# A change to a kernel

A Trainium2 kernel in Tile. Each change is traced through the code before it is run; then its result is given, and at the end why.

## The inputs

From the reference program:

~~~python
D_MODEL = 1024
BATCH = 1
SEQ = 1024
DEPTH = 2
N_EVEN = (DEPTH + 1) // 2
N_ODD = DEPTH // 2
ALPHA = (2.0 * DEPTH) ** 0.25
BETA = (8.0 * DEPTH) ** -0.25
LN_EPS = 1e-5
CONV_DIM = D_MODEL // 2
CONV_WIDTH = 31
SGU_DIM = D_MODEL // 2
SGU_GROUPS = 4
SGU_GROUP_DIM = SGU_DIM // SGU_GROUPS
CHUNK = 128
AB_IN = 2 * CONV_DIM + 2 * SGU_DIM
AB_MIX = CONV_DIM + SGU_DIM
RWKV_HEAD = 64
RWKV_HEADS = D_MODEL // RWKV_HEAD
DECAY_LORA = 64
AAA_LORA = 64
GATE_LORA = 128
GN_EPS = 64e-5
FFN_HIDDEN = -(-8 * D_MODEL // (3 * 256)) * 256
kernel_name = 'hybrid_conv_sgu_rwkv7_deepnorm'
~~~

The reference program's inputs, by name, type and shape:

~~~text
x: float32 [1, 1024, 1024]
ab_w_in: float32 [1, 1024, 2048]
ab_b_in: float32 [1, 2048]
conv_w: float32 [1, 31, 1, 512]
conv_b: float32 [1, 512]
conv_norm_g: float32 [1, 512]
conv_norm_b: float32 [1, 512]
sgu_norm_g: float32 [1, 512]
sgu_norm_b: float32 [1, 512]
sgu_w: float32 [1, 4, 128, 128]
sgu_b: float32 [1, 4, 128]
ab_w_out: float32 [1, 1024, 1024]
ab_b_out: float32 [1, 1024]
rwkv_mu: float32 [1, 6, 1024]
rwkv_w_rkv: float32 [1, 3, 1024, 1024]
rwkv_w0: float32 [1, 1024]
rwkv_w_w1: float32 [1, 1024, 64]
rwkv_w_w2: float32 [1, 64, 1024]
rwkv_a0: float32 [1, 1024]
rwkv_a_w1: float32 [1, 1024, 64]
rwkv_a_w2: float32 [1, 64, 1024]
rwkv_g_w1: float32 [1, 1024, 128]
rwkv_g_w2: float32 [1, 128, 1024]
rwkv_k_k: float32 [1, 1024]
rwkv_k_a: float32 [1, 1024]
rwkv_r_k: float32 [1, 16, 64]
rwkv_ln_g: float32 [1, 1024]
rwkv_ln_b: float32 [1, 1024]
rwkv_w_out: float32 [1, 1024, 1024]
ffn_w_in: float32 [2, 1024, 5632]
ffn_w_out: float32 [2, 2816, 1024]
ln_mix_g: float32 [2, 1024]
ln_mix_b: float32 [2, 1024]
ln_ffn_g: float32 [2, 1024]
ln_ffn_b: float32 [2, 1024]
~~~

## The kernel

This version passes the check below. Parts that the changes do not touch are left out, as marked.

~~~python
from contextlib import ExitStack
import itertools
import math
import concourse.bass as bass
import concourse.tile as tile
from concourse import mybir
from concourse.masks import make_identity
F32 = mybir.dt.float32
F32R = mybir.dt.float32r
F16 = mybir.dt.float16
U8 = mybir.dt.uint8
U32 = mybir.dt.uint32
AF = mybir.ActivationFunctionType
ALU = mybir.AluOpType
PSUM = bass.MemoryType.PSUM
DRAM = bass.MemoryType.DRAM
P = 128
D = 1024
T = 1024
KT = 8
TH = 512
HID = 2816
NHT = HID // P
TAPS = 31
ALPHA = 4.0 ** 0.25
LN_EPS = 1e-5
GN_EPS = 64e-5
CDEC = math.exp(-0.5)
NH = 16
COLS = [("b_in", 12), ("conv_w", 4 * TAPS), ("conv_b", 4), ("cn_g", 4), ("cn_b", 4),
        ("mu", 48), ("w0", 8), ("a0", 8), ("k_k", 8), ("k_a", 8), ("r_k", 8),
        ("mix0_g", 8), ("mix0_b", 8), ("ffn0_g", 8), ("ffn0_b", 8), ("mix1_g", 8), ("mix1_b", 8)]
COFF = {}
_o = 0
for _n, _c in COLS:
    COFF[_n] = _o
    _o += _c
NCOLS = _o
ROWS = ["ab_b_out", "mix0_g", "mix0_b", "ffn0_g", "ffn0_b", "mix1_g", "mix1_b", "ffn1_g", "ffn1_b",
        "rln_g", "rln_b"]
HROWS = ["b_v", "sn_g", "sn_b", "sgu_b"]
class Ctx:
    pass
def f(ap):
    return ap.bitcast(F32)
SLOT = 1056
N_ARENA, N_W, N_RAW, N_T = 32, 8, 3, 6
NB_A, NB_B, NB_C = 3, 3, 2
GF = 2
HG = 4
INV = 1
ORDER = "ECIDPICPICEICPICDIPICICDPIPICICPI"
SCAN_EARLY = 26
CONV_DVE = ((0, 0), (1, 0), (2, 0), (3, 0), (3, 1))
CONV_POOL = ((0, 1), (1, 1), (2, 1))
PUMP = dict(dve=7, pool=3)
def build(tc, xT, xtok, w_ab, w_abv, w_abo, cols, rows, hrows, sguw, f_in, f_out, w_r, w_k, w_v, w_o,
          l_w1, l_a1, l_g1, l_w2, l_a2, l_g2, out, dbg=None):
    nc = tc.nc
    c = Ctx()
    c.tc, c.nc = tc, nc
    with ExitStack() as es:
        setup(c, es, cols, rows, hrows)
        dram = es.enter_context(tc.tile_pool(name="dram", bufs=1, space=DRAM))
        xres = dram.tile([T, D], F32, name="xres")
        scr = {n: dram.tile([8, P, 8, P], F32, name=f"scr_{n}") for n in ("R", "K", "KN", "KA", "SW")}
        scrv = dram.tile([T, D], F32, name="scr_v")
        scry = dram.tile([T, D], F32, name="scr_y")
        def show(n, tiles):
            if dbg is not None and n in dbg:
                for i, a in enumerate(tiles):
                    nc.sync.dma_start(dbg[n][i * P:(i + 1) * P, :], a)
        xs, acc = phase_a(c, xT, xtok, w_ab, w_abv, w_abo, sguw)
        show("a", acc)
        x1 = ffn(c, 0, xs, acc, f_in, f_out, "ffn0", fp32_out=True, spill=xres)
        if dbg is not None and "b" in dbg:
            nc.sync.dma_start(dbg["b"], xres)
        scan = phase_d(c, scr, scrv, scry, l_g2)
        phase_c(c, x1, scr, scrv, w_r, w_k, w_v, l_w1, l_a1, l_g1, l_w2, l_a2, scan)
        if dbg is not None and "R" in dbg:
            for n in scr:
                nc.sync.dma_start(dbg[n], scr[n])
            nc.sync.dma_start(dbg["V"], scrv)
        for _ in scan:
            pass
        if dbg is not None and "Y" in dbg:
            nc.sync.dma_start(dbg["Y"], scry)
        xs, acc = phase_e(c, scry, xres, w_o)
        show("e", acc)
        ffn(c, 1, xs, acc, f_in, f_out, "ffn1", final=out)
def setup(c, es, cols, rows, hrows):
    nc, tc = c.nc, c.tc
    const = es.enter_context(tc.tile_pool(name="const", bufs=1))
    c.pool = es.enter_context(tc.tile_pool(name="arena", bufs=1))
    c.psum = es.enter_context(tc.tile_pool(name="psum", bufs=1, space=PSUM))
    c.const = const
    colt = const.tile([P, NCOLS], F32, name="colt")
    nc.sync.dma_start(colt, cols)
    c.col = lambda n, i=0: colt[:, COFF[n] + i:COFF[n] + i + 1]
    c.colr = lambda n, i, k: colt[:, COFF[n] + i:COFF[n] + i + k]
    c.row = lambda n: rows[ROWS.index(n):ROWS.index(n) + 1, :]
    c.hrow = lambda n: hrows[HROWS.index(n):HROWS.index(n) + 1, :]
    c.ident = const.tile([P, P], F32, name="ident")
    make_identity(nc, c.ident)
    c.mhalf = const.tile([P, 64], F32, name="mhalf")
    nc.vector.memset(c.mhalf, -0.5)
def big(c, name, dtype=F32, cols=1024):
    t = c.pool.tile([P, SLOT * 4 // mybir.dt.size(dtype)], dtype, name=name, tag="big", bufs=N_ARENA)
    return t[:, 0:cols]
def tmp(c, name, dtype=F32):
    return c.pool.tile([P, 512], dtype, name=name, tag="t", bufs=N_T)
def small(c, shape, name, tag, bufs=4):
    return c.pool.tile(shape, F32, name=name, tag=tag, bufs=bufs)
def bank(c, which, name, shape=None, dtype=F32):
    return c.psum.tile(shape or [P, 512], dtype, name=name, tag="ps" + which,
                       bufs=dict(a=NB_A, b=NB_B, c=NB_C)[which])
def bcast_row(c, row_ap, n, name):
    t = c.pool.tile([P, 1024], F32, name=name, tag="row", bufs=2)
    c.nc.sync.dma_start(t[:, 0:n], row_ap[:, 0:n].to_broadcast([P, n]))
    return t
def raw_load(c, src, n=1024):
    raw = c.pool.tile([P, 1024], F32, name="wraw", tag="wraw", bufs=N_RAW)
    c.nc.sync.dma_start(raw[:, 0:n], src)
    return raw
def load_unit(c, src, arena=False, lo_eng=None):
    nc = c.nc
    raw = raw_load(c, src)
    if arena:
        hi, lo = big(c, "whi", F32R), big(c, "wlo", F32R)
    else:
        hi = c.pool.tile([P, 1024], F32R, name="whi", tag="w", bufs=N_W)
        lo = c.pool.tile([P, 1024], F32R, name="wlo", tag="w", bufs=N_W)
    nc.scalar.copy(hi, raw)
    (lo_eng or nc.vector).tensor_tensor(lo, raw, f(hi), op=ALU.subtract)
    return hi, lo
def split(c, hi, lo, src, on_act=True, eng=None):
    nc = c.nc
    if on_act:
        nc.scalar.copy(hi, src)
    else:
        nc.vector.tensor_copy(hi, src)
    return (eng or nc.vector).tensor_tensor(lo, src, f(hi), op=ALU.subtract)
def pace(c, ins):
    c.tc.add_manual_dep(ins.ins, c.last_mm.ins.name, mybir.DependencyInfo(
        mybir.DependencyClass.NoSync, mybir.DependencyReason.SCHED_ONLY), reason="pace")
    return ins
def act_half(c, name):
    r = []
    for q in range(4):
        hi = big(c, f"{name}h", F32R).rearrange("p (k t) -> p k t", k=2)
        lo = big(c, f"{name}l", F32R).rearrange("p (k t) -> p k t", k=2)
        r.append((hi, lo))
    return r
def mm3(c, ps, lhs, rhs, start, stop, ls, rs):
    nc = c.nc
    (ah, al), (bh, bl) = lhs, rhs
    nc.tensor.matmul(ps, ls(ah), rs(bh), start=start, stop=False)
    nc.tensor.matmul(ps, ls(ah), rs(bl), start=False, stop=False)
    c.last_mm = nc.tensor.matmul(ps, ls(al), rs(bh), start=False, stop=stop)
def proj_T(c, ps, unit, xs, m=P):
    for k in range(KT):
        mm3(c, ps, unit, xs[k // 2], k == 0, k == KT - 1, lambda w: w[:, k * m:(k + 1) * m],
            lambda a: a[:, k % 2, 0:TH])
def proj_tok(c, ps, units, xs, t, turn=None):
    for k in range(KT):
        mm3(c, ps, xs[k // 2], units[k // 2], k == 0, k == KT - 1, lambda a: a[:, k % 2, t * P:(t + 1) * P],
            lambda w: w[:, (k % 2) * 512:(k % 2) * 512 + 512])
        if turn:
            turn(k)
def norm_stats(c, n):
    return small(c, [P, n // 512, 6], "bst", f"bst{n // 512}")
def norm(c, dst, src, n, st=None):
    nc = c.nc
    if st is None:
        st = norm_stats(c, n)
        for i in range(n // 512):
            nc.vector.bn_stats(st[:, i, :], src[:, i * 512:(i + 1) * 512])
    mv = small(c, [P, 2], "bmv", "bmv")
    nc.vector.bn_aggr(mv, st)
    ve = small(c, [P, 1], "ve", "ve")
    nc.vector.tensor_scalar_add(ve, mv[:, 1:2], LN_EPS)
    r = small(c, [P, 1], "rstd", "rstd")
    nc.gpsimd.tensor_tensor(r, ve, c.mhalf[:, 0:1], op=ALU.pow)
    if dst is None:
        return mv[:, 0:1], r
    nb = small(c, [P, 1], "nb", "nb")
    nc.vector.scalar_tensor_tensor(nb, mv[:, 0:1], -1.0, r, op0=ALU.mult, op1=ALU.mult)
    nc.scalar.activation(dst, src, AF.Identity, bias=nb, scale=r)
def ln_to_T(c, acc, tt, gname, g_row, b_row, dest, fp32_out=False, st=None):
    nc = c.nc
    norm(c, acc, acc, D, st)
    h, col = tt // 4, (tt % 4) * P
    for q in range(2):
        pt = bank(c, "b", "pt", [P, 4, P])
        for j in range(4):
            nc.tensor.transpose(pt[:, j, :], acc[:, (q * 4 + j) * P:(q * 4 + j + 1) * P], c.ident)
        if not fp32_out:
            tm = tmp(c, "lntmp").rearrange("p (j t) -> p j t", j=4)
        for j in range(4):
            k = q * 4 + j
            d = dest[h][k // 2][:, k % 2, col:col + P] if fp32_out else tm[:, j, :]
            if j % 2 == 0:
                nc.vector.tensor_scalar(d, pt[:, j, :], c.col(gname + "_g", k), c.col(gname + "_b", k),
                                        op0=ALU.mult, op1=ALU.add)
            else:
                nc.scalar.activation(d, pt[:, j, :], AF.Identity, bias=c.col(gname + "_b", k),
                                     scale=c.col(gname + "_g", k))
        if not fp32_out:
            for e in range(2):
                hi, lo = dest[h][q * 2 + e]
                split(c, hi[:, :, col:col + P], lo[:, :, col:col + P], tm[:, 2 * e:2 * e + 2, :])
    nc.gpsimd.tensor_tensor(acc, acc, g_row, op=ALU.mult)
    nc.gpsimd.tensor_tensor(acc, acc, b_row, op=ALU.add)
def ln_rows(c, name):
    return bcast_row(c, c.row(name + "_g"), D, "g_row"), bcast_row(c, c.row(name + "_b"), D, "b_row")
def phase_a(c, xT, xtok, w_ab, w_abv, w_abo, sguw):
    nc = c.nc
    xs = []
    def load_x(h):
        xh = act_half(c, "x")
        for q in range(4):
            raw = raw_load(c, xT[h, :, q * 1024:(q + 1) * 1024])
            rv = raw.rearrange("p (k t) -> p k t", k=2)
            split(c, xh[q][0], xh[q][1], rv)
        xs.append(xh)
    yin = [None] * 4
    consts = {}
    def load_consts():
        ca, cb, cc = big(c, "ca"), big(c, "cb"), big(c, "cc")
        for d, n in ((ca[:, 0:512], "b_v"), (ca[:, 512:], "sn_g"), (cb[:, 0:512], "sn_b"), (cb[:, 512:], "sgu_b")):
            nc.sync.dma_start(d, c.hrow(n).to_broadcast([P, 512]))
            consts[n] = d
        wsT = cc[:, 0:512].rearrange("p (g t) -> p g t", g=4)
        nc.sync.dma_start(wsT, sguw)
        nc.gpsimd.affine_select(wsT, wsT, pattern=[[0, 4], [1, P]], compare_op=ALU.is_ge, fill=0.0, base=0,
                                channel_multiplier=-1)
        consts["wsT"] = wsT
    yz, acc = [None, None], [None] * 8
    queue, co = {}, []
    def pump(n=None):
        for k, g in list(queue.items()):
            for _ in range(n or PUMP[k]):
                if next(g, "end") == "end":
                    del queue[k]
                    break
    ready = set()
    done = {(j, h): False for j in range(4) for h in range(2)}
    def drain(h):
        while not all(done[j, h] for j in range(4)):
            pump(1)
    def in_proj():
        for j in range(4):
            wv, wg = load_unit(c, w_ab[j]), load_unit(c, w_ab[4 + j])
            if j == 0:
                load_x(1)
                load_consts()
            for h in range(2):
                pv = bank(c, "a", "pv")
                proj_T(c, pv, wv, xs[h])
                pump()
                pg = bank(c, "a", "pg")
                proj_T(c, pg, wg, xs[h])
                sg = tmp(c, "sg")
                nc.scalar.activation(sg, pg, AF.Sigmoid, bias=c.col("b_in", 4 + j))
                if j == h == 0:
                    co.extend([[big(c, "co").rearrange("p (k t) -> p k t", k=2) for _ in range(2)] for _ in range(2)])
                    queue.update(dve=conv_dve(), pool=conv_pool())
                if h == 0:
                    yin[j] = big(c, "yin", cols=30 + T)
                    nc.vector.memset(yin[j][:, 0:30], 0.0)
                nc.vector.scalar_tensor_tensor(yin[j][:, 30 + h * TH:30 + (h + 1) * TH], pv, c.col("b_in", j), sg,
                                               op0=ALU.add, op1=ALU.mult)
                ready.add((j, h))
                pump()
        u = [[big(c, "u").rearrange("p (k t) -> p k t", k=2) for _ in range(2)] for _ in range(2)]
        for j in range(4):
            wu = load_unit(c, w_ab[8 + j])
            for h in range(2):
                pu = bank(c, "a", "pu")
                proj_T(c, pu, wu, xs[h])
                nc.scalar.activation(u[h][j // 2][:, j % 2, :], pu, AF.Gelu_apprx_tanh, bias=c.col("b_in", 8 + j))
                pump()
        return u
    def v_proj(tt, units, v):
        p = bank(c, "a", "pvv")
        proj_tok(c, p, units, xs[tt // 4], tt % 4)
        v[tt] = tmp(c, "v")
        nc.vector.tensor_tensor(v[tt], p, consts["b_v"], op=ALU.add)
        nc.scalar.activation(v[tt], v[tt], AF.Gelu_apprx_tanh)
        mean, r = norm(c, None, v[tt], 512)
        nc.vector.scalar_tensor_tensor(v[tt], v[tt], mean, consts["sn_g"], op0=ALU.subtract, op1=ALU.mult)
        nc.vector.scalar_tensor_tensor(v[tt], v[tt], r, consts["sn_b"], op0=ALU.mult, op1=ALU.add)
    def v_mix(tt, v, u):
        h, t = tt // 4, tt % 4
        p = bank(c, "c", "psv", [P, 4, P])
        for g in range(4):
            nc.tensor.matmul(p[:, g, :], v[tt][:, g * P:(g + 1) * P], consts["wsT"][:, g, :], start=True, stop=True)
        z = tmp(c, "z").rearrange("p (g t) -> p g t", g=4)
        nc.vector.tensor_tensor(z, p, consts["sgu_b"].rearrange("p (g t) -> p g t", g=4), op=ALU.add)
        for e in range(2):
            ut = u[h][e][:, :, t * P:(t + 1) * P]
            nc.vector.tensor_tensor(ut, z[:, 2 * e:2 * e + 2, :], ut, op=ALU.mult)
        if t == 3:
            for e in range(2):
                split(c, yz[h][2 + e][0], yz[h][2 + e][1], u[h][e])
    def taps(j, h):
        return (co[h][j // 2][:, j % 2, :], lambda i: yin[j][:, h * TH + i:h * TH + i + TH],
                lambda i: c.col("conv_w", j * TAPS + i), c.col("conv_b", j))
    def conv_dve():
        for j, h in CONV_DVE:
            while (j, h) not in ready:
                yield
            o, src, w, b = taps(j, h)
            pace(c, nc.vector.tensor_scalar(o, src(0), w(0), b, op0=ALU.mult, op1=ALU.add))
            for i in range(1, TAPS):
                yield
                pace(c, nc.vector.scalar_tensor_tensor(o, src(i), w(i), o, op0=ALU.mult, op1=ALU.add))
            done[j, h] = True
            yield
    def conv_pool():
        ring = Ring(c, "ctap", 512, 2)
        for j, h in CONV_POOL:
            while (j, h) not in ready:
                yield
            o, src, w, b = taps(j, h)
            pace(c, nc.scalar.activation(o, src(0), AF.Identity, bias=b, scale=w(0)))
            for i in range(1, TAPS):
                yield
                t_ = ring()
                pace(c, nc.scalar.activation(t_, src(i), AF.Copy, scale=w(i)))
                nc.gpsimd.tensor_tensor(o, t_, o, op=ALU.add)
            done[j, h] = True
            yield
    def conv_norm(tt, yn):
        h, t = tt // 4, tt % 4
        pt = bank(c, "b", "ct", [P, 4, P])
        for j in range(4):
            nc.tensor.transpose(pt[:, j, :], co[h][j // 2][:, j % 2, t * P:(t + 1) * P], c.ident)
        yn[tt] = tmp(c, "yn")
        norm(c, yn[tt], pt.rearrange("p j t -> p (j t)"), 512)
    def conv_act(tt, yn):
        h, t = tt // 4, tt % 4
        p2 = bank(c, "b", "ct2", [P, 4, P])
        for j in range(4):
            nc.tensor.transpose(p2[:, j, :], yn[tt][:, j * P:(j + 1) * P], c.ident)
        ys = tmp(c, "ys").rearrange("p (j t) -> p j t", j=4)
        for j in range(4):
            nc.scalar.activation(ys[:, j, :], p2[:, j, :], AF.Silu, bias=c.col("cn_b", j), scale=c.col("cn_g", j))
        if t == 0:
            yz[h] = act_half(c, "yz")
        for e in range(2):
            hi, lo = yz[h][e]
            split(c, hi[:, :, t * P:(t + 1) * P], lo[:, :, t * P:(t + 1) * P], ys[:, 2 * e:2 * e + 2, :])
    xn = [None, None]
    load_x(0)
    c.scan = scan_const(c)
    u = in_proj()
    units = [load_unit(c, w_abv[q]) for q in range(4)]
    v, yn = {}, {}
    for tt in range(9):
        if tt < 8:
            v_proj(tt, units, v)
            pump()
        if tt == 0 or tt == 4:
            drain(tt // 4)
        if tt > 0:
            conv_act(tt - 1, yn)
            v_mix(tt - 1, v, u)
        if tt < 8:
            conv_norm(tt, yn)
    bo = [tmp(c, "bo_row") for _ in range(2)]
    for n in range(2):
        nc.sync.dma_start(bo[n], c.row("ab_b_out")[:, n * 512:(n + 1) * 512].to_broadcast([P, 512]))
    units = [load_unit(c, w_abo[q], arena=q < 4) for q in (4, 5, 6, 7, 0, 1, 2, 3)]
    rows_ = ln_rows(c, "mix0")
    def out_proj(tt):
        h, t = tt // 4, tt % 4
        a = acc[tt] = big(c, "acc")
        raw = raw_load(c, xtok[tt * P:(tt + 1) * P, :])
        nc.scalar.activation(a, raw, AF.Copy, scale=ALPHA)
        for n in range(2):
            s = slice(n * 512, (n + 1) * 512)
            nc.gpsimd.tensor_tensor(a[:, s], a[:, s], bo[n], op=ALU.add)
        for n in range(2):
            s = slice(n * 512, (n + 1) * 512)
            p = bank(c, "a", "po")
            for i, q in enumerate((4, 5, 6, 7, 0, 1, 2, 3)):
                mm3(c, p, yz[h][q // 2], units[i], i == 0, i == 7, lambda y: y[:, q % 2, t * P:(t + 1) * P],
                    lambda w: w[:, s])
            nc.vector.tensor_tensor(a[:, s], a[:, s], p, op=ALU.add)
    for tt in range(8):
        out_proj(tt)
        if tt % 4 == 3:
            xn[tt // 4] = act_half(c, "xm")
        if tt >= 4:
            ln_to_T(c, acc[tt - 4], tt - 4, "mix0", rows_[0], rows_[1], xn)
    for tt in range(4, 8):
        ln_to_T(c, acc[tt], tt, "mix0", rows_[0], rows_[1], xn)
    return xn, acc
def ffn(c, layer, xs, acc, f_in, f_out, lnname, fp32_out=False, final=None, spill=None):
    nc = c.nc
    g_row, b_row = ln_rows(c, lnname)
    def up(js):
        us = {}
        for j in js:
            us[j] = [load_unit(c, f_in[layer, 2 * j + e]) for e in range(2)]
            hs[j] = (big(c, "hh", F32R), big(c, "hl", F32R))
        if len(js) > 1 and js[0] == 0:
            order = [(j, h) for h in range(2) for j in js]
        else:
            order = [(j, h) for j in js for h in range(2)]
        for j, h in order:
            pp = []
            for u in us[j]:
                p = bank(c, "a", "pu")
                proj_T(c, p, u, xs[h])
                pp.append(p)
            sg = tmp(c, "sg")
            nc.scalar.activation(sg, pp[0], AF.Silu)
            nc.vector.tensor_tensor(sg, pp[1], sg, op=ALU.mult)
            split(c, hs[j][0][:, h * TH:(h + 1) * TH], hs[j][1][:, h * TH:(h + 1) * TH], sg)
    dest = []
    def down(js, hs, first, last):
        units = [load_unit(c, f_out[layer, j]) for j in js]
        for tt in range(8):
            a = acc[tt]
            if last:
                st[tt] = norm_stats(c, D)
            for n in range(2):
                p = bank(c, "bc"[n], "pd")
                for i in range(len(js)):
                    mm3(c, p, hs[i], units[i], i == 0, i == len(js) - 1,
                        lambda y: y[:, tt * P:(tt + 1) * P], lambda w: w[:, n * 512:(n + 1) * 512])
                an = a[:, n * 512:(n + 1) * 512]
                nc.vector.scalar_tensor_tensor(an, an, ALPHA if first else 1.0, p, op0=ALU.mult, op1=ALU.add)
                if last:
                    nc.vector.bn_stats(st[tt][:, n, :], an)
            if last and final is not None:
                ln_out(tt)
            elif last and tt > 0:
                ln(tt - 1)
        if last and final is None:
            ln(7)
    st = [None] * 8
    def ln_out(tt):
        a, rows_ = acc[tt], slice(tt * P, (tt + 1) * P)
        if tt in (0, 2, 4):
            norm(c, a, a, D, st[tt])
            nc.gpsimd.tensor_tensor(a, a, g_row, op=ALU.mult)
            nc.gpsimd.tensor_tensor(a, a, b_row, op=ALU.add)
            nc.sync.dma_start(final[rows_, :], a)
            return
        mean, r = norm(c, None, a, D, st[tt])
        for n in range(2):
            s = slice(n * 512, (n + 1) * 512)
            nc.vector.scalar_tensor_tensor(a[:, s], a[:, s], mean, g_row[:, s], op0=ALU.subtract, op1=ALU.mult)
            nc.vector.scalar_tensor_tensor(a[:, s], a[:, s], r, b_row[:, s], op0=ALU.mult, op1=ALU.add)
            (nc.sync if n else nc.scalar).dma_start(final[rows_, s], a[:, s])
    def ln(tt):
        a = acc[tt]
        if tt % 4 == 0:
            dest.append([big(c, "x1").rearrange("p (k t) -> p k t", k=2) for _ in range(4)] if fp32_out
                        else act_half(c, "xf"))
        ln_to_T(c, a, tt, lnname, g_row, b_row, dest, fp32_out=fp32_out, st=st[tt])
        if spill is not None:
            nc.sync.dma_start(spill[tt * P:(tt + 1) * P, :], a)
    hs = {}
    groups = [list(range(i, i + GF)) for i in range(0, NHT, GF)]
    up(groups[0])
    for g, pg in zip(groups[1:], groups[:-2]):
        for i in g:
            up([i])
        down(pg, [hs[i] for i in pg], pg[0] == 0, False)
    for i in groups[-1]:
        up([i])
    g = groups[-2] + groups[-1]
    down(g, [hs[i] for i in g], False, True)
    return dest
def phase_c(c, x1, scr, scrv, w_r, w_k, w_v, l_w1, l_a1, l_g1, l_w2, l_a2, scan):
    nc = c.nc
    sel2 = c.scan.sel2
    ghid = c.ghid = [big(c, f"ghid{i}", F32R) for i in range(2)]
    def spill(n, k, h, src):
        dst = scr[n][4 * h:4 * h + 4, :, k, :].rearrange("c p t -> p c t")
        nc.sync.dma_start(dst, src.rearrange("p (c t) -> p c t", c=4))
    def mix_steps(h, i, r):
        x = x1[h]
        for k in range(KT):
            if k % 2 == 0:
                r.append((big(c, "xih", F32R).rearrange("p (k t) -> p k t", k=2),
                          big(c, "xil", F32R).rearrange("p (k t) -> p k t", k=2)))
            xk = x[k // 2][:, k % 2, :]
            xx = tmp(c, "xx")
            nc.gpsimd.tensor_tensor(xx[:, 1:TH], xk[:, 0:TH - 1], xk[:, 1:TH], op=ALU.subtract)
            if h == 0:
                nc.vector.tensor_scalar_mul(xx[:, 0:1], xk[:, 0:1], -1.0)
            else:
                nc.vector.tensor_tensor(xx[:, 0:1], c.xlast[:, k:k + 1], xk[:, 0:1], op=ALU.subtract)
            t_ = tmp(c, "xit")
            nc.vector.scalar_tensor_tensor(t_, xx, c.col("mu", i * 8 + k), xk, op0=ALU.mult, op1=ALU.add)
            hi, lo = r[k // 2]
            split(c, hi[:, k % 2, :], lo[:, k % 2, :], t_)
            yield
    pending = []
    def start(h, i):
        r = []
        pending.append(mix_steps(h, i, r))
        return r
    def step(n=1):
        for _ in range(n):
            if pending and next(pending[0], "end") == "end":
                pending.pop(0)
    def flush():
        while pending:
            step()
    def lora1(xi, src, m, func, hi=None, lo=None):
        u = load_unit(c, src)
        p = bank(c, "c", "pl")
        proj_T(c, p[0:m, :], u, xi, m)
        t_ = tmp(c, "l1")
        if func is None:
            nc.scalar.copy(t_[0:m, :], p[0:m, :])
        else:
            nc.scalar.activation(t_[0:m, :], p[0:m, :], func)
        if hi is None:
            hi, lo = tmp(c, "l1h", F32R)[0:m, :], tmp(c, "l1l", F32R)[0:m, :]
        split(c, hi, lo, t_[0:m, :])
        return hi, lo
    def lora2(u, hid, k):
        p = bank(c, "c", "pl")
        mm3(c, p, u, hid, True, True, lambda w: w[0:64, k * P:(k + 1) * P], lambda a: a)
        return p
    def do_w(h, xi):
        hw = lora1(xi, l_w1, 64, AF.Tanh)
        uw = load_unit(c, l_w2)
        for k in range(KT):
            p = lora2(uw, hw, k)
            sw = sp()
            nc.scalar.activation(sw, p, AF.Sigmoid, bias=c.col("w0", k))
            spill("SW", k, h, sw)
            step()
    def do_k(h, ha, xi):
        ua = load_unit(c, l_a2)
        for q in range(4):
            kk = big(c, "kk").rearrange("p (k t) -> p k t", k=2)
            aa = big(c, "aa").rearrange("p (k t) -> p k t", k=2)
            pn = bank(c, "b", "pn", [P, 4, 4])
            for e in range(2):
                k = 2 * q + e
                pa = lora2(ua, ha, k)
                nc.scalar.activation(aa[:, e, :], pa, AF.Sigmoid, bias=c.col("a0", k))
                p = bank(c, "a", "pk")
                proj_T(c, p, load_unit(c, w_k[k]), xi)
                nc.scalar.activation(kk[:, e, :], p, AF.Copy, scale=c.col("k_k", k))
                k2 = tmp(c, "k2")
                nc.scalar.activation(k2, kk[:, e, :], AF.Square)
                for t in range(4):
                    nc.tensor.matmul(pn[:, t, 2 * e:2 * e + 2], k2[:, t * P:(t + 1) * P], sel2, start=True,
                                     stop=True)
                ka = sp()
                nc.vector.tensor_scalar(ka, aa[:, e, :], -1.0, c.col("k_a", k), op0=ALU.add, op1=ALU.mult)
                nc.vector.scalar_tensor_tensor(ka, ka, 1.0, p, op0=ALU.add, op1=ALU.mult)
                spill("K", k, h, ka)
# ... lines 564 to 567 left out
            for e in range(2):
                k = 2 * q + e
                pb = bank(c, "b", "pb")
                rx = tmp(c, "rx")
                nc.scalar.copy(rx.rearrange("p (t h d) -> p t h d", t=4, h=2),
                               rn[:, :, 2 * e:2 * e + 2].unsqueeze(3).to_broadcast([P, 4, 2, 64]))
                for t in range(4):
                    nc.tensor.transpose(pb[:, t * P:(t + 1) * P], rx[:, t * P:(t + 1) * P], c.ident)
                kn = sp()
                nc.vector.tensor_tensor(kn, kk[:, e, :], pb, op=ALU.mult)
# ... lines 578 to 581 left out
    def do_r(h, xi):
        for k in range(KT):
            p = bank(c, "a", "pr")
            proj_T(c, p, load_unit(c, w_r[k]), xi)
            r = sp()
            nc.scalar.copy(r, p)
            spill("R", k, h, r)
            step()
    def do_v(h, xi, turn=None):
        for n in range(2):
            units = [load_unit(c, w_v[n, q]) for q in range(4)]
            for t in range(4):
                p = bank(c, "a", "pv")
                proj_tok(c, p, units, xi, t, turn)
                v = sp()
                nc.scalar.copy(v, p)
                tt = h * 4 + t
                nc.sync.dma_start(scrv[tt * P:(tt + 1) * P, n * 512:(n + 1) * 512], v)
                step()
    def do_g(h, xi):
        lora1(xi, l_g1, P, AF.Sigmoid, hi=ghid[0][:, h * TH:(h + 1) * TH], lo=ghid[1][:, h * TH:(h + 1) * TH])
# ... lines 603 to 611 left out
    for h in range(2):
# ... lines 613 to 621 left out
        if h == 0:
# ... lines 623 to 626 left out
            do_v(h, xv)
        else:
            xr = start(h, 0)
            do_g(h, xg)
# ... lines 631 to 634 left out
            turns = itertools.islice(scan, SCAN_EARLY)
            do_v(h, xv, lambda k: k % 2 and next(turns, None))
def level_view(ap, m, second):
    v = ap.rearrange("p h (b e m) -> p h b e m", e=2, m=m)
    return v[:, :, :, 1 if second else 0, :]
def scan_const(c):
    nc, const = c.nc, c.const
    s = Ctx()
    PR = HG // 2
    s.sel2 = const.tile([P, 2], F32, name="sel2")
    nc.gpsimd.memset(s.sel2, 1.0)
    nc.gpsimd.affine_select(s.sel2, s.sel2, pattern=[[-64, 2]], compare_op=ALU.is_ge, fill=0.0, base=0,
                            channel_multiplier=1)
    nc.gpsimd.affine_select(s.sel2, s.sel2, pattern=[[64, 2]], compare_op=ALU.is_ge, fill=0.0, base=63,
                            channel_multiplier=-1)
    s.ident16 = const.tile([P, P], F16, name="ident16")
    nc.vector.tensor_copy(s.ident16, c.ident)
    s.rst = const.tile([P, PR, P], F32, name="rst")
    nc.vector.memset(s.rst, 1.0)
    nc.vector.memset(s.rst[:, :, 0:1], 0.0)
    s.mA = const.tile([P, 4, P], U8, name="mA")
    mtmp = lambda n: c.pool.tile([P, 1024], F32, name="mtmp", tag="row", bufs=2)[:, 0:n]
    ta = mtmp(512).rearrange("p (a t) -> p a t", a=4)
    nc.gpsimd.memset(ta, 1.0)
    for i in range(4):
        nc.gpsimd.affine_select(ta[:, i, :], ta[:, i, :], pattern=[[1, P]], compare_op=ALU.is_ge, fill=0.0,
                                base=-(i % 2), channel_multiplier=-1)
    nc.vector.tensor_copy(s.mA, ta)
    s.mT, s.mTT = {}, {}
    m = 1
    while m < P:
        nb = P // (2 * m)
        for which in (0, 1):
            t_ = mtmp(P)
            nc.gpsimd.memset(t_, 1.0)
            v = t_.rearrange("p (b e m) -> p b e m", e=2, m=m)
            lo_, hi_ = (-m, 2 * m - 1) if which == 0 else (0, m - 1)
            nc.gpsimd.affine_select(v, v, pattern=[[-2 * m, nb], [0, 2], [0, m]], compare_op=ALU.is_ge,
                                    fill=0.0, base=lo_, channel_multiplier=1)
            nc.gpsimd.affine_select(v, v, pattern=[[2 * m, nb], [0, 2], [0, m]], compare_op=ALU.is_ge,
                                    fill=0.0, base=hi_, channel_multiplier=-1)
            nc.gpsimd.memset(v[:, :, 1 - which, :], 0.0)
            d = const.tile([P, HG, 64], U8, name=f"mk{m}_{which}")
            for hh in range(HG):
                nc.vector.tensor_copy(d[:, hh, :].rearrange("p (b m) -> p b m", m=m), v[:, :, which, :])
            (s.mTT if which else s.mT)[m] = d
        m *= 2
    s.rkb = const.tile([P, 8, 2], F32, name="rkb")
    nc.vector.memset(s.rkb, 0.0)
    nc.vector.tensor_copy(s.rkb[0:64, :, 0], c.colr("r_k", 0, 8)[0:64, :])
    nc.vector.tensor_copy(s.rkb[64:128, :, 1], c.colr("r_k", 0, 8)[64:128, :])
    s.bm = const.tile([P, PR, P], F32, name="bm")
    nc.vector.memset(s.bm, 0.0)
    nc.vector.memset(s.bm[0:64, :, 0:64], 1.0)
    nc.vector.memset(s.bm[64:128, :, 64:128], 1.0)
    return s
class Ring:
    def __init__(self, c, name, n, count, dtype=F32):
        self.bufs, self.i = [], 0
        per = SLOT * 4 // mybir.dt.size(dtype) // n
        while len(self.bufs) < count:
            t = big(c, name, dtype, cols=per * n)
            for k in range(min(per, count - len(self.bufs))):
                self.bufs.append(t[:, k * n:(k + 1) * n])
    def __call__(self):
        r = self.bufs[self.i % len(self.bufs)]
        self.i += 1
        return r
def phase_d(c, scr, scrv, scry, l_g2):
    nc, tc, sc = c.nc, c.tc, c.scan
    NG = NH // HG
    PR = HG // 2
    W = PR * P
    NA = INV + 2
    A4 = lambda a: a.rearrange("p (a t) -> p a t", a=4)
    A2 = lambda a: a.rearrange("p (a t) -> p a t", a=PR)
    AH = lambda a: a.rearrange("p (h t) -> p h t", h=HG)
    flat = lambda a: a.rearrange("p a b -> p (a b)")
    ghid, R1 = c.ghid, {}
    def rings(plan, n, dtype=F32):
        pool, at = Ring(c, plan[0][0], n, sum(k for _, k in plan), dtype).bufs, 0
        for name, k in plan:
            r = Ring.__new__(Ring)
            r.bufs, r.i = pool[at:at + k], 0
            at += k
            R1[name] = r
# ... lines 721 to 726 left out
    rings([("lt", 2), ("L", 2), ("Tm", 2), ("Tt", 2), ("G", 2)], HG * P, F16)
    at = [big(c, "AT") for _ in range(NA * HG // 2)]
    AT = [[A4(at[(b * HG + h) // 2][:, (h % 2) * 512:(h % 2) * 512 + 512]) for h in range(HG)] for b in range(NA)]
    for i, t_ in enumerate(at):
        (nc.vector if i % 2 else nc.gpsimd).memset(t_, 0.0)
        for e in range(2):
            nc.vector.tensor_scalar_mul(t_[:, e * 512 + P:e * 512 + 2 * P], c.ident, -1.0)
    for b in R1["G"].bufs:
        nc.gpsimd.memset(b, 0.0)
    S = [None] * NG
    fresh = [True]
    def keep(ins):
        if fresh[0]:
            pace(c, ins)
        fresh[0] = False
        c.last_mm = ins
    def mm(*a, **k):
        keep(nc.tensor.matmul(*a, **k))
    def tr(*a):
        keep(nc.tensor.transpose(*a))
    def load(n, ch, g):
        u = Ctx()
# ... lines 749 to 751 left out
        for pair in (("SW", "KN"), ("KA", "K"), ("R",)):
            t_ = tmp(c, "ld") if len(pair) > 1 else R1["R"]()
            for e, nm in enumerate(pair):
                d = A2(t_[:, e * W:(e + 1) * W])
                nc.sync.dma_start(d, scr[nm][ch, :, ks, :])
# ... lines 757 to 760 left out
    def cumulate(u):
# ... lines 762 to 768 left out
        u.dmid = small(c, [P, PR, 1], "dmid", "dmid", NG + 1)
        nc.scalar.activation(u.dmid, u.clx[:, :, 0:1], AF.Exp, scale=CDEC)
        u.dend = small(c, [P, PR, 1], "dend", "dend", NG + 2)
        nc.scalar.activation(u.dend, u.clx[:, :, 128:129], AF.Exp, scale=-CDEC)
        if ch > 0:
            u.dm = A2(R1["dm"]())
# ... lines 775 to 778 left out
    def decay(u):
        ld = u.ld
        E, Em = u.clx, A2(R1["Em"]())
        nc.scalar.activation(Em, u.clx[:, :, 1:129], AF.Exp, scale=CDEC)
        nc.scalar.activation(E[:, :, 0:129], u.clx[:, :, 0:129], AF.Exp, scale=-CDEC)
        u.ra = A2(R1["ra"]())
        u.kt, u.bt, u.rk = A2(R1["kt"]()), A2(R1["bt"]()), A2(R1["rk"]())
# ... lines 786 to 793 left out
    def scores(u):
        u.AT = AT[u.n % NA]
        u.lt = AH(R1["lt"]())
        for h in range(HG):
            rows = slice((h % 2) * 64, (h % 2) * 64 + 64)
            k = h // 2
            p = bank(c, "c", "pA", [P, 4, P])
            mm(flat(p[:, 0:2, :]), u.bt[rows, k, :], u.ra[rows, k, :], start=True, stop=True)
            mm(flat(p[:, 2:4, :]), u.kt[rows, k, :], u.ra[rows, k, :], start=True, stop=True)
            nc.vector.copy_predicated(u.AT[h], sc.mA, p)
            nc.scalar.copy(u.lt[:, h, :], u.AT[h][:, 1, :])
            yield
        pb = bank(c, "c", "pb")
        for k in range(PR):
            mm(pb[:, 2 * k:2 * k + 2], u.rk[:, k, :], sc.rkb[:, u.g * PR + k, :], start=True, stop=True)
        u.bon = small(c, [P, HG], "bon", "bon", NA)
        nc.vector.tensor_copy(u.bon, pb[:, 0:HG])
        yield
        for nm, src in (("ktm", u.kt), ("btm", u.bt)):
            p = bank(c, "c", "ptm", [P, PR, P])
            for k in range(PR):
                tr(p[:, k, :], src[:, k, :], c.ident)
            d = A2(R1[nm]())
            nc.scalar.copy(d, p)
# ... lines 818 to 827 left out
        nc.scalar.copy(u.L, p16)
        nc.vector.copy_predicated(level_view(u.Tt, 1, True), sc.mTT[1].unsqueeze(3), level_view(u.lt, 1, True))
        nc.vector.copy_predicated(level_view(u.Tm, 1, False), sc.mT[1].unsqueeze(3), level_view(u.L, 1, False))
        yield
    def inverse(u):
        L, Tm, Tt = u.L, u.Tm, u.Tt
        v4 = lambda a, m: a.rearrange("p h (b m) -> p h b m", m=m)
        for m in (2, 4, 8, 16, 32, 64):
            G = AH(R1["G"]())
            pX = bank(c, "b", "pX", [P, 2, HG, 64])
            pg, pt = pX[:, 0], pX[:, 1]
            for h in range(HG):
                mm(pg[:, h, :], L[:, h, :], level_view(Tt, m, True)[:, h], start=True, stop=True)
            nc.scalar.copy(level_view(G, m, True), v4(pg, m))
            if m == 64:
                u.TT = AH(R1["TT"]())
                nc.scalar.copy(u.TT, Tt)
            yield
            for h in range(HG):
                mm(pt[:, h, :], Tm[:, h, :], level_view(G, m, True)[:, h], start=True, stop=True)
            if m < 64:
                nc.vector.copy_predicated(level_view(Tt, m, True), v4(sc.mTT[m], m), v4(pt, m))
# ... lines 850 to 856 left out
    def chain(u, nxt):
# ... lines 858 to 862 left out
        def add(name, p, l, r):
            mm(p, l, r, start=name not in begun, stop=False, skip_group_check=True)
            begun.add(name)
# ... lines 866 to 891 left out
        U = R1["U"]()
        nc.scalar.copy(U, p1)
        yield
        py = bank(c, "a", "py")[:, 0:W]
# ... lines 896 to 945 left out
    def through(gen):
        for _ in gen:
            pass
# ... lines 949 to 981 left out
    units = [[load_unit(c, w_o[n, q], arena=n == 1) for q in range(4)] for n in range(2)]
    acc, xn, ys = [None] * 8, [None, None], [None] * 8
    def get_y(tt):
        y = raw_load(c, scry[tt * P:(tt + 1) * P, :])
        yh = big(c, "yh", F32R).rearrange("p (k t) -> p k t", k=KT)
        yl = big(c, "yl", F32R).rearrange("p (k t) -> p k t", k=KT)
        for q in range(2):
            pt = bank(c, "b", "pt", [P, 4, P])
            for j in range(4):
                k = q * 4 + j
                nc.tensor.transpose(pt[:, j, :], y[:, k * P:(k + 1) * P], c.ident)
            split(c, yh[:, q * 4:q * 4 + 4, :], yl[:, q * 4:q * 4 + 4, :], pt)
        return yh, yl
    def mmh(tt, n):
        p = bank(c, "a", "po")
        for k in range(KT):
            mm3(c, p, ys[tt], units[n][k // 2], k == 0, k == KT - 1, lambda y_: y_[:, k, :],
                lambda w: w[:, (k % 2) * 512:(k % 2) * 512 + 512])
        an = acc[tt][:, n * 512:(n + 1) * 512]
        nc.vector.tensor_tensor(an, an, p, op=ALU.add)
    def load_acc(tt):
        acc[tt] = big(c, "acc")
        raw = raw_load(c, xres[tt * P:(tt + 1) * P, :])
        nc.gpsimd.tensor_scalar(acc[tt], raw, ALPHA, None, op0=ALU.mult)
    for h in range(2):
        ts = range(4 * h, 4 * h + 4)
        for tt in ts:
# ... lines 1009 to 1016 left out
        for tt in ts:
# ... lines 1018 to 1022 left out
def layout(i):
    import numpy as np
    A = lambda n: np.ascontiguousarray(np.asarray(i[n]))
# ... lines 1026 to 1029 left out
    def stat(w, n):
        return np.ascontiguousarray(w.reshape(KT, P, n, P).transpose(2, 1, 0, 3)).reshape(n, P, KT * P)
    def mov(w):
        return np.ascontiguousarray(w.reshape(4, 2, P, 512).transpose(0, 2, 1, 3)).reshape(4, P, 1024)
# ... lines 1034 to 1064 left out
    def l1(w):
        m = w.shape[1]
        t_ = w.reshape(KT, P, m).transpose(1, 0, 2).reshape(P, KT * m)
        return np.ascontiguousarray(np.concatenate([t_] * (1024 // (KT * m)), axis=1))
# ... lines 1069 to 1073 left out
def kernel(**inputs):
# ... lines 1075 to 1079 left out
    for n, a in layout(inputs).items():
        arrays[f"in_{n}_dram"] = a
        args[n] = nc.dram_tensor(f"in_{n}_dram", a.shape, mybir.dt.from_np(a.dtype), kind="ExternalInput").ap()
    args["out"] = nc.dram_tensor("out_0_dram", (T, D), F32, kind="ExternalOutput").ap()
# ... lines 1084 to 1088 left out
~~~

## The check

Each version is built for the chip and then run in the instruction-level simulator with its race detector on. The run must end, and the outputs must be finite and agree with the reference within bounds. A version can fail by a data race, a semaphore race, a deadlock, NaN or inf, wrong values, a read of memory that it has not written, or a refusal by the build. The simulator fills memory that was never written with NaN and refuses most reads of bytes that still belong to an earlier tile. Tile gives a tile its slot at its first write; tiles of one tag take their slots in the order in which the code first writes them, while other ready work may be reordered; a deadlock over slots is found when the kernel is built.

## Change 1, to the kernel above

~~~diff
--- before.py
+++ after.py
@@ -51,8 +51,8 @@
 INV = 1
 ORDER = "ECIDPICPICEICPICDIPICICDPIPICICPI"
 SCAN_EARLY = 26
-CONV_DVE = ((0, 0), (1, 0), (2, 0), (3, 0), (3, 1))
-CONV_POOL = ((0, 1), (1, 1), (2, 1))
+CONV_DVE = ((0, 0), (1, 0), (2, 0), (3, 0), (2, 1), (3, 1))
+CONV_POOL = ((0, 1), (1, 1))
 PUMP = dict(dve=7, pool=3)
 def build(tc, xT, xtok, w_ab, w_abv, w_abo, cols, rows, hrows, sguw, f_in, f_out, w_r, w_k, w_v, w_o,
           l_w1, l_a1, l_g1, l_w2, l_a2, l_g2, out, dbg=None):
@@ -169,7 +169,7 @@
             turn(k)
 def norm_stats(c, n):
     return small(c, [P, n // 512, 6], "bst", f"bst{n // 512}")
-def norm(c, dst, src, n, st=None):
+def norm(c, dst, src, n, st=None, shift=False):
     nc = c.nc
     if st is None:
         st = norm_stats(c, n)
@@ -181,10 +181,12 @@
     nc.vector.tensor_scalar_add(ve, mv[:, 1:2], LN_EPS)
     r = small(c, [P, 1], "rstd", "rstd")
     nc.gpsimd.tensor_tensor(r, ve, c.mhalf[:, 0:1], op=ALU.pow)
-    if dst is None:
+    if dst is None and not shift:
         return mv[:, 0:1], r
     nb = small(c, [P, 1], "nb", "nb")
     nc.vector.scalar_tensor_tensor(nb, mv[:, 0:1], -1.0, r, op0=ALU.mult, op1=ALU.mult)
+    if dst is None:
+        return nb, r
     nc.scalar.activation(dst, src, AF.Identity, bias=nb, scale=r)
 def ln_to_T(c, acc, tt, gname, g_row, b_row, dest, fp32_out=False, st=None):
     nc = c.nc
@@ -235,7 +237,7 @@
         nc.gpsimd.affine_select(wsT, wsT, pattern=[[0, 4], [1, P]], compare_op=ALU.is_ge, fill=0.0, base=0,
                                 channel_multiplier=-1)
         consts["wsT"] = wsT
-    yz, acc = [None, None], [None] * 8
+    acc = [None] * 8
     queue, co = {}, []
     def pump(n=None):
         for k, g in list(queue.items()):
@@ -272,15 +274,19 @@
                                                op0=ALU.add, op1=ALU.mult)
                 ready.add((j, h))
                 pump()
-        u = [[big(c, "u").rearrange("p (k t) -> p k t", k=2) for _ in range(2)] for _ in range(2)]
-        for j in range(4):
-            wu = load_unit(c, w_ab[8 + j])
+    def u_proj(j):
+        wu = load_unit(c, w_ab[8 + j])
+        for h in range(2):
+            pu = bank(c, "a", "pu")
+            proj_T(c, pu, wu, xs[h])
+            g = tmp(c, "ug")
+            nc.scalar.activation(g, pu, AF.Gelu_apprx_tanh, bias=c.col("b_in", 8 + j))
+            z = u[h][j // 2][:, j % 2, :]
+            nc.vector.tensor_tensor(z, z, g, op=ALU.mult)
+            pump()
+        if j % 2 == 1:
             for h in range(2):
-                pu = bank(c, "a", "pu")
-                proj_T(c, pu, wu, xs[h])
-                nc.scalar.activation(u[h][j // 2][:, j % 2, :], pu, AF.Gelu_apprx_tanh, bias=c.col("b_in", 8 + j))
-                pump()
-        return u
+                split(c, yz[h][2 + j // 2][0], yz[h][2 + j // 2][1], u[h][j // 2])
     def v_proj(tt, units, v):
         p = bank(c, "a", "pvv")
         proj_tok(c, p, units, xs[tt // 4], tt % 4)
@@ -290,19 +296,15 @@
         mean, r = norm(c, None, v[tt], 512)
         nc.vector.scalar_tensor_tensor(v[tt], v[tt], mean, consts["sn_g"], op0=ALU.subtract, op1=ALU.mult)
         nc.vector.scalar_tensor_tensor(v[tt], v[tt], r, consts["sn_b"], op0=ALU.mult, op1=ALU.add)
-    def v_mix(tt, v, u):
+    def v_mix(tt, v):
         h, t = tt // 4, tt % 4
         p = bank(c, "c", "psv", [P, 4, P])
         for g in range(4):
             nc.tensor.matmul(p[:, g, :], v[tt][:, g * P:(g + 1) * P], consts["wsT"][:, g, :], start=True, stop=True)
-        z = tmp(c, "z").rearrange("p (g t) -> p g t", g=4)
-        nc.vector.tensor_tensor(z, p, consts["sgu_b"].rearrange("p (g t) -> p g t", g=4), op=ALU.add)
         for e in range(2):
-            ut = u[h][e][:, :, t * P:(t + 1) * P]
-            nc.vector.tensor_tensor(ut, z[:, 2 * e:2 * e + 2, :], ut, op=ALU.mult)
-        if t == 3:
-            for e in range(2):
-                split(c, yz[h][2 + e][0], yz[h][2 + e][1], u[h][e])
+            nc.vector.tensor_tensor(u[h][e][:, :, t * P:(t + 1) * P], p[:, 2 * e:2 * e + 2, :],
+                                    consts["sgu_b"].rearrange("p (g t) -> p g t", g=4)[:, 2 * e:2 * e + 2, :],
+                                    op=ALU.add)
     def taps(j, h):
         return (co[h][j // 2][:, j % 2, :], lambda i: yin[j][:, h * TH + i:h * TH + i + TH],
                 lambda i: c.col("conv_w", j * TAPS + i), c.col("conv_b", j))
@@ -331,47 +333,54 @@
                 nc.gpsimd.tensor_tensor(o, t_, o, op=ALU.add)
             done[j, h] = True
             yield
-    def conv_norm(tt, yn):
+    def conv_norm(tt):
         h, t = tt // 4, tt % 4
         pt = bank(c, "b", "ct", [P, 4, P])
         for j in range(4):
             nc.tensor.transpose(pt[:, j, :], co[h][j // 2][:, j % 2, t * P:(t + 1) * P], c.ident)
-        yn[tt] = tmp(c, "yn")
-        norm(c, yn[tt], pt.rearrange("p j t -> p (j t)"), 512)
-    def conv_act(tt, yn):
+        nb, r = norm(c, None, pt.rearrange("p j t -> p (j t)"), 512, shift=True)
+        for e in range(2):
+            nc.scalar.activation(co[h][e][:, :, t * P:(t + 1) * P], pt[:, 2 * e:2 * e + 2, :], AF.Identity, bias=nb,
+                                 scale=r)
+    def conv_act(tt):
         h, t = tt // 4, tt % 4
         p2 = bank(c, "b", "ct2", [P, 4, P])
         for j in range(4):
-            nc.tensor.transpose(p2[:, j, :], yn[tt][:, j * P:(j + 1) * P], c.ident)
+            nc.tensor.transpose(p2[:, j, :], co[h][j // 2][:, j % 2, t * P:(t + 1) * P], c.ident)
         ys = tmp(c, "ys").rearrange("p (j t) -> p j t", j=4)
         for j in range(4):
             nc.scalar.activation(ys[:, j, :], p2[:, j, :], AF.Silu, bias=c.col("cn_b", j), scale=c.col("cn_g", j))
-        if t == 0:
-            yz[h] = act_half(c, "yz")
         for e in range(2):
             hi, lo = yz[h][e]
             split(c, hi[:, :, t * P:(t + 1) * P], lo[:, :, t * P:(t + 1) * P], ys[:, 2 * e:2 * e + 2, :])
     xn = [None, None]
     load_x(0)
     c.scan = scan_const(c)
-    u = in_proj()
+    in_proj()
     units = [load_unit(c, w_abv[q]) for q in range(4)]
-    v, yn = {}, {}
-    for tt in range(9):
-        if tt < 8:
-            v_proj(tt, units, v)
-            pump()
-        if tt == 0 or tt == 4:
-            drain(tt // 4)
+    u = [[big(c, "u").rearrange("p (k t) -> p k t", k=2) for _ in range(2)] for _ in range(2)]
+    v = {}
+    for tt in range(8):
+        v_proj(tt, units, v)
+        pump()
         if tt > 0:
-            conv_act(tt - 1, yn)
-            v_mix(tt - 1, v, u)
-        if tt < 8:
-            conv_norm(tt, yn)
+            v_mix(tt - 1, v)
+    yz = [act_half(c, "yz") for _ in range(2)]
+    for j in range(4):
+        u_proj(j)
+        if j == 0:
+            v_mix(7, v)
+        if j % 2 == 0:
+            drain(j // 2)
+            for t in range(4):
+                conv_norm(j * 2 + t)
+        else:
+            for t in range(4):
+                conv_act(j * 2 - 2 + t)
     bo = [tmp(c, "bo_row") for _ in range(2)]
     for n in range(2):
         nc.sync.dma_start(bo[n], c.row("ab_b_out")[:, n * 512:(n + 1) * 512].to_broadcast([P, 512]))
-    units = [load_unit(c, w_abo[q], arena=q < 4) for q in (4, 5, 6, 7, 0, 1, 2, 3)]
+    units = [load_unit(c, w_abo[q], arena=q >= 4) for q in range(8)]
     rows_ = ln_rows(c, "mix0")
     def out_proj(tt):
         h, t = tt // 4, tt % 4
@@ -384,8 +393,8 @@
         for n in range(2):
             s = slice(n * 512, (n + 1) * 512)
             p = bank(c, "a", "po")
-            for i, q in enumerate((4, 5, 6, 7, 0, 1, 2, 3)):
-                mm3(c, p, yz[h][q // 2], units[i], i == 0, i == 7, lambda y: y[:, q % 2, t * P:(t + 1) * P],
+            for q in range(8):
+                mm3(c, p, yz[h][q // 2], units[q], q == 0, q == 7, lambda y: y[:, q % 2, t * P:(t + 1) * P],
                     lambda w: w[:, s])
             nc.vector.tensor_tensor(a[:, s], a[:, s], p, op=ALU.add)
     for tt in range(8):
~~~

### Trace

1. Hunks in diff order.
   - `CONV_DVE` gains (2,1) and `CONV_POOL` loses it. This touches the two conv generators, `co` and `yin`.
   - `norm` gains `shift`, returning `nb, r` instead of applying them. Tags `nb`, `rstd`.
   - `yz` is no longer preset to `[None, None]`.
   - The u projection leaves `in_proj` for `u_proj(j)`. New tile `ug` (tag "t"), an in-place multiply on `u[h][j // 2][:, j % 2, :]`, and a split into `yz[h][2 + j // 2]`.
   - `v_mix` drops `z` and writes mix plus `sgu_b` straight into `u`.
   - `conv_norm` writes the normalised values back into `co`; `conv_act` transposes from `co`.
   - The driver allocates `u` before the v loop and `yz` after it, then loops `u_proj`, `v_mix(7)`, `drain`, `conv_norm`, `conv_act`.
   - `w_abo` units are taken in order 0..7, with `arena=q >= 4`, and `out_proj` iterates q directly.

2. Conv lists. The pairs are (0,0),(1,0),(2,0),(3,0),(2,1),(3,1) on DVE and (0,1),(1,1) on Pool. All eight keys of `done` are covered once, so `drain` can end. A pair takes 31 `next` calls. The DVE generator needs 186 calls at 7 per pump. The queue starts before the second pump of j=h=0, so `in_proj` gives 15 pumps, the v loop 8, and each `u_proj` 2. After `u_proj(0)` there are 25 pumps, or 175 calls; the four h=0 pairs ended at call 124. `drain(0)` therefore closes at once, and the last DVE pair ends in the second pump of `u_proj(1)` (27 × 7 = 189).

3. `norm(..., shift=True)`. With `dst` None and `shift` True the early return is skipped, `nb` is written by `scalar_tensor_tensor`, and `return nb, r` follows. The v path calls without `shift` and still gets `mv[:, 0:1], r`. The `mv` reader in `v_proj` is unchanged. Closed by `if dst is None and not shift:`.

4. Names. `u_proj` and `v_mix` refer to `u` and `yz` as variables of `phase_a`. `u = [[big(c, "u")...` runs before the v loop and `yz = [act_half(...)` before the u loop. Both are bound before the first call that uses them.

5. Operand legality. The new `v_mix` add takes one PSUM input, `p[:, 2 * e:2 * e + 2, :]`, one SBUF input, and writes SBUF on VectorE. The Trainium skill's PSUM page allows at most one PSUM tensor input for a VectorE instruction, which holds here. The multiply in `u_proj` has two SBUF inputs, both starting at partition 0. The `conv_norm` activation reads PSUM with `[P,1]` bias and scale and writes fp32 SBUF.

6. Who writes `u` before `u_proj` reads it? The writer is `v_mix(tt)`, into `u[h][e][:, :, t * P:(t + 1) * P]` with h = tt // 4 and t = tt % 4. The v loop is `for tt in range(8)`, with `if tt > 0: v_mix(tt - 1, v)`.
   - First trip tt=0: no mix.
   - tt=1: `v_mix(0)` writes `u[0][0]` and `u[0][1]`, columns 0:128 of both k halves.
   - tt=5: `v_mix(4)` writes `u[1][0]` and `u[1][1]`, columns 0:128.
   - Last trip tt=7: `v_mix(6)` writes `u[1][*]`, columns 256:384.

   After the loop `u[0][*]` is complete in columns 0:512. In `u[1][*]` only columns 0:384 of each k half are written; 384:512 await `v_mix(7)`.

7. Where does `v_mix(7)` stand against the first reader? The loop body is `u_proj(j)` first, then `if j == 0: v_mix(7, v)`. `u_proj(0)` at h=0 reads `z = u[0][0][:, 0, :]`, all 512 columns written. At h=1 it takes `z = u[1][0][:, 0, :]`, shape [128, 512], and runs `nc.vector.tensor_tensor(z, z, g, op=ALU.mult)`. `z` is an input over all 512 columns, of which 384:512 have had no write since the tile was made. The read covers 128 columns × 4 B = 512 B per partition of unwritten bytes.

8. Could the scheduler bring `v_mix(7)` ahead of that multiply? Both access `u[1][0][:, 0, 384:512]`. In code order the multiply reads and writes those bytes and `v_mix(7)` then overwrites them. Tile tracks write-after-read and write-after-write from the order of the code, so the add is held behind the multiply on every schedule.

9. Consequence beyond the read. `v_mix(7)` then writes p + sgu_b there, so any NaN in those columns is replaced by finite numbers before the `u_proj(1)` split. Those columns for j=0, tt=7 lose the Gelu factor: rows 896..1023 of the first 128 sgu channels would be wrong even if the read went unremarked. For j=1, 2, 3 `v_mix(7)` has already run, so `z` is complete there.

10. Which bytes would be read? Tag "big" has 32 slots: xs 16, consts 3, co 4, yin 4 and ctap 1 make 28, and `u` brings it to 32. `u[1][0]` therefore probably stands in a slot not used before, whose unwritten columns the simulator fills with NaN; if a freed slot is taken, they belong to an earlier tile. Either way it is a read of bytes this tile never wrote.

11. Slots for `yz`, as a build deadlock would come earlier. The first `yz` writes are the `u_proj(1)` splits: 4 tiles (`yz[0][2]`, `yz[1][2]`). By then the three consts tiles are past their last reader, `v_mix(7)`. The four yin and ctap are free once the generators end. DVE ends at pump 27, before the split. Pool needs 62 calls plus some waiting calls at 3 per pump, ending around pump 23. That gives 8 free. The splits use 4 and `conv_act(0..3)` uses 4 (`yz[0][0]`, `yz[0][1]`), reaching exactly 32. `u_proj(2)` needs no arena tile. At j=2 `conv_norm` writes `co` in place. At j=3 the split needs 4 more, after `u[0][0]` and `u[1][0]` and the 16 xs tiles have had their last readers. No cycle appears.

12. Other tags. "w" holds the four `w_abv` units in 8 slots until `v_proj(7)`, then the u units in turn; the last eight go to `w_abo` q=0..3. Tag "t" has six slots: v tiles (at most two live), `ug`, `ys` and sg tiles are short-lived. Bank "c" still serves one `psv` at a time.

13. `conv_norm` in place. Transposes read `co[h][j // 2][:, j % 2, t * P:(t + 1) * P]` into `pt`, and the activation overwrites those same columns from `pt`. The value in `co` is then in token-major form, block j at the same columns, and `conv_act` transposes block j back. The layout agrees block by block, and `drain(h)` precedes it.

14. `w_abo`: `units[q]` pairs with `yz[h][q // 2]`, q % 2. Both now run 0..7 in the same order, so the index agrees.

15. Weighing: the conv move, the norm change, the `yz` slots and the output projection hold. The one fault is certain on every schedule: `u_proj(0)` at h=1 reads `u[1][0][:, 0, 384:512]` before `v_mix(7)` has written it. It is met first as a read of unwritten memory. The NaN that it yields and the missing Gelu factor come after. The forecast is a failure by that read.

Verdict before the run: it reads memory that it has not written, or goes out of bounds (chance of passing: 3 in 100).

### Result

The version read memory that it had not written, or went out of bounds.

~~~text
RuntimeError: Attempt to read data for sbuf tensor u_997 (id: 126) accessed memory that's partially uninitialized
~~~

## Trying a fix

Step 7 found it: u_997 fits u[1][0], a tile named "u". At h=1, u_proj(0) reads all 512 columns of its first half before v_mix(7) writes columns 384:512, hence "partially uninitialized". The message prints no column; id 126 only identifies the tensor. The mix must precede the loop.

~~~diff
--- before.py
+++ after.py
@@ -367,8 +367,7 @@
             v_mix(tt - 1, v)
     yz = [act_half(c, "yz") for _ in range(2)]
+    v_mix(7, v)
     for j in range(4):
         u_proj(j)
-        if j == 0:
-            v_mix(7, v)
         if j % 2 == 0:
             drain(j // 2)
~~~

All eight mixes now write u before any multiply reads it, which also restores the lost Gelu factor. Tile counts are unchanged, and v[7] and the constants end earlier. The first yz tiles still bring the arena to exactly 32: xs 16, co 4, u 4, yz 8, with both conv generators ended by pump 27. A second fault hidden in the in-place co path or that full arena is the remaining risk, judged small. Chance of passing: 90 in 100.

The patched version passed the check.

The pass confirms in the simulator that the late mix was the fault, and in the build that the arena's slots suffice; the patched version was not run on a chip. The try's "exactly 32" counts two tiles too many for the point where `conv_act(0..3)` has written its `yz` tiles: `u[0][0]` and `u[1][0]` have their last readers in the splits of `u_proj(1)`, before `conv_act` in the code, so 30 tiles are still in use there. The patch cures the fault. It gives up putting `u_proj(0)`'s projections ahead of `v_mix(7)`'s matmuls in the order of the code. Any place before the h=1 multiply of `u_proj(0)` would also have served.

## Why change 1 failed

The deciding rule is that unwritten bytes may as a rule not be read; it comes from the stated check, and the order comes from the code. Before the change `in_proj` filled every column of `u` with Gelu, so a late `v_mix` only multiplied finished values. A chip would be harmed too (not run): the unmultiplied mix would stay for tokens 896..1023 of the first 128 channels, whatever was read.

The trace in hindsight. Step 7 decided it, with step 8 ruling out a rescue by scheduling; both hold. Recounted: 15 + 8 + 2 = 25 pumps give 175 DVE calls after `u_proj(0)`; the four h=0 pairs end at call 124 and all six at 186, inside pump 27. Pool spends 6 waiting calls plus 62, ending in pump 23. Step 10 left open whether the slot was fresh: its count of 32 allows a fresh slot but does not by itself prove one, because `yin[0]` has its last reader in Pool's pump 13, before `v_mix(4)` first writes `u[1][0]`, so by the count its slot may already be free. Step 11's "reaching exactly 32" is false as a count of tiles still in use: it keeps `u[0][0]` and `u[1][0]` in the sum after the splits of `u_proj(1)` have read them for the last time. Its conclusion that no cycle appears stands. The patched version's pass agrees with that conclusion and with steps 12 to 14 in the simulator, though no run tested those hunks alone.

To carry over. When an overwrite becomes an in-place multiply and its loops are reordered, check for each consumer that all the bytes it reads have been written before it, those of the producer's last, delayed iteration included.
